# A change to a kernel

A Trainium2 kernel in raw Bass. Each change is traced through the code before it is run; then its result is given, and at the end why.

## The inputs

From the reference program:

~~~python
D_MODEL = 1024
BATCH = 1
SEQ = 512
DEPTH = 2
GRID_W = 64
CTX_LEN = 256
N_MIXERS = 2
N_LAYERS_A = (DEPTH + N_MIXERS - 1) // N_MIXERS
N_LAYERS_B = DEPTH // N_MIXERS
N_MOD = 6
NORM_EPS = 1e-6
CHUNK = 128
GMLP_WIDTH = 2 * D_MODEL
GMLP_GROUP_CH = 128
GMLP_GROUPS = GMLP_WIDTH // GMLP_GROUP_CH
LN_EPS = 1e-5
RWKV_HEAD = 64
RWKV_HEADS = D_MODEL // RWKV_HEAD
DECAY_LORA = 64
AAA_LORA = 64
GATE_LORA = 160
GN_EPS = 64e-5
N_DIR = 2
N_GROUPS = 4
EXPERTS_PER_GROUP = 8
N_EXPERTS = N_GROUPS * EXPERTS_PER_GROUP
EXPERT_HIDDEN = 512
TOP_K = 2
MOE_BLOCK = 128
HEAD_DIM = 64
BLOCK = 128
A_HEADS = 8
A_KV_HEADS = 2
A_WINDOW = 128
B_HEADS = 8
B_CONFIGS = ((128, 1), (512, 4), (2048, 16))
NUM_BUCKETS = 32
MAX_DISTANCE = 2048
C_HEADS = 16
C_Q_RANK = 256
C_KV_RANK = 128
C_NOPE = 64
C_ROPE = 32
C_V = 64
ROPE_THETA = 10000.0
EPS = 1e-6
A_WIDTH = A_HEADS * HEAD_DIM
A_KV_WIDTH = A_KV_HEADS * HEAD_DIM
B_WIDTH = B_HEADS * HEAD_DIM
AB_WIDTH = A_WIDTH + B_WIDTH
def setup_inputs(seed=0):
    out = dict(first_inputs(seed))
    for name, value in second_inputs(seed + 1).items():
        if name != "x":
            out[name + "_2"] = value
    return out
def setup_inputs(seed=0):
    import zlib
    import numpy as np
    out = dict(_drawn_inputs(seed))
    spreads = {}
    factors = {'ga_b_in': 4.689,
     'ga_ln_g': 3.171,
     'ga_ln_b': 8.0,
     'ga_b_out': 4.057,
     'rw_w1': 6.46,
     'rw_w2': 7.443,
     'rw_a1': 2.755,
     'rw_k_k': 2.849,
     'rw_ln_g': 2.81,
     'rw_ln_b': 8.0,
     'moe_b_grp': 4.407,
     'moe_b_exp': 7.235,
     'norm_w_2': 8.0,
     'ab_sinks_2': 8.0,
     'c_q_norm_2': 8.0,
     'c_kv_norm_2': 8.0,
     'final_norm_2': 2.817}
    for name, (base, spread) in spreads.items():
        noise = np.random.default_rng([zlib.crc32(name.encode()), seed]).standard_normal(out[name].shape)
        drawn = base * np.exp(spread * noise) if base else spread * noise
        out[name] = jnp.asarray(drawn.astype(out[name].dtype))
    for name, factor in factors.items():
        out[name] = (out[name] * factor).astype(out[name].dtype)
    return out
~~~

## The kernel

This version passes the check below. Parts that the changes do not touch are left out, as marked.

~~~python
from contextlib import ExitStack, contextmanager
import numpy as np
import concourse.bass as bass
from concourse import mybir
P = 128
F32 = mybir.dt.float32
I32 = mybir.dt.int32
U32 = mybir.dt.uint32
ALU = mybir.AluOpType
ACT = mybir.ActivationFunctionType
AX = mybir.AxisListType.X
D = 1024
KD = D // P
T = 512
TC = 256
NT = T // P
NTA = (T + TC) // P
TA = T + TC
# ... lines 19 to 22 left out
HALF = 512
# ... lines 24 to 26 left out
def signals(nc, names, soft=None):
    soft = soft or {}
    with ExitStack() as held:
        sems = [soft[n] if n in soft else held.enter_context(nc.semaphore(n)) for n in names.split()]
        hard = [s for n, s in zip(names.split(), sems) if n not in soft]
        yield sems
        with nc.Block() as block:
# ... lines 34 to 37 left out
            if len(hard) < len(sems):
# ... lines 39 to 44 left out
class Chain:
    def __init__(self, eng, sem):
        self.eng, self.sem, self.n = eng, sem, 0
# ... lines 48 to 54 left out
def rows(ap, offset, n, parts=P):
    return bass.AP(tensor=ap.tensor, offset=ap.offset + offset, ap=[[0, parts], [1, n]])
def side_by_side(parts):
    where, cols, at = {}, [], 0
# ... lines 59 to 67 left out
def scan_constants():
    i, j = np.meshgrid(np.arange(P), np.arange(P), indexing="ij")
    at, to = np.meshgrid(np.arange(P) % CHUNK, np.arange(CHUNK), indexing="ij")
    parts = {
        "head_ones": i // 64 == j // 64, "head_pick": i[:, :2] // 64 == j[:, :2], "ident64": at == to,
        "lt0": at < to, "le0": at <= to, "lt1": at > to, "le1": at >= to,
        "scan_keep": np.tile((np.arange(TA) % CHUNK != 0), (P, 1)),
    }
    size, n = 2, 0
# ... lines 77 to 85 stand in the diff
def blocks_beyond(nt):
    return 2 * -(-(nt * P - CAP) // ROWS)
WHERE, CONST = constants()
ONES = WHERE["ones"][0]
SCAN_WHERE, SCAN_CONST = scan_constants()
class Core:
    def __init__(self, nc, held, ins):
        self.nc, self.ins = nc, ins
        sb = lambda name, shape, dt=F32: held.enter_context(nc.sbuf_tensor(name, shape, dt))
        self.x = sb("x_tokens", [P, NTA, D])
        self.const = sb("const_cols", [P, CONST.shape[1]])
        self.ps = held.enter_context(nc.psum_tensor("banks", [P, 8, HALF], F32))
        self.calls = 0
        self.soft = {n: held.enter_context(nc.semaphore(n)) for n in
                     "cols_in params_in pos_in x_in x_in0 x_in1 y_out y_out0 y_out1 back_in0 back_in1".split()}
        self.y_rows = nc.dram_tensor("y_rows", [E * CAP + blocks_beyond(NTA) * ROWS, D], F32, kind="Internal").ap()
        self.mods = nc.dram_tensor("mods", [2, 2, NMOD, D], F32, kind="Internal").ap()
    def c(self, name, parts=P):
        at, n = WHERE[name]
# ... lines 105 to 110 left out
    return bass.AP(tensor=ins["ada_b"].tensor, offset=ins["ada_b"].offset + (layer * NMOD + m0) * D + j * QW, ap=[[0, 2], [D, m1 - m0], [1, QW]])
def load_start(core, c_cols):
    nc, ins = core.nc, core.ins
    FIRST = 2
    with ExitStack() as held:
        sb = lambda name, shape, dt=F32: held.enter_context(nc.sbuf_tensor(name, shape, dt))
# ... lines 117 to 120 left out
        sems = held.enter_context(signals(nc, "c_in const_in x_loaded silu_done c_turned c_ready cleared bias_in w_in0 w_in1 product added scaled stored dve_chain"))
        c_in, const_in, x_loaded, silu_done, c_turned, c_ready, cleared, bias_in, w_in0, w_in1, product, added, scaled, stored, chain_s = sems
# ... lines 123 to 177 left out
def norm_turn(core, tiles, gains, shifts, eps, hT, keep=None, loads=None, router=None):
# ... lines 179 to 185 left out
    with ExitStack() as held:
        sb = lambda name, shape, dt=F32: held.enter_context(nc.sbuf_tensor(f"{name}_{tag}", shape, dt))
# ... lines 188 to 193 left out
        sems = held.enter_context(signals(nc, "spread_in squared rooted rstd_ready scaled h_ready turned moved_low moved_high dve_chain act_chain"))
        spread_in, squared, rooted, rstd_ready, scaled, h_ready, turned, moved_low, moved_high, chain_s, act_s = sems
        if keep is not None:
            keep, kept = keep
        with nc.Block() as block:
# ... lines 199 to 208 left out
            def _(act):
# ... lines 210 to 215 left out
                for j, t in enumerate(tiles):
# ... lines 217 to 219 left out
                    act.wait_ge(turned, 2 * j + 2)
# ... lines 221 to 223 left out
            def _(dve):
# ... lines 225 to 230 left out
                def evacuate(j):
                    dve.wait_ge(turned, 2 * j + 1)
                    dve.tensor_copy(hT[:, 0:4, tiles[j] * P:(tiles[j] + 1) * P],
                                    core.ps[:, 2 * (j % 2), :].rearrange("p (k c) -> p k c", k=4)).then_inc(moved_low, 1)
                for j, t in enumerate(tiles):
                    if j >= deep:
                        dve.wait_ge(turned, 2 * (j - deep + 1))
# ... lines 238 to 249 left out
            def _(pe):
# ... lines 251 to 259 left out
                for j in range(n):
# ... lines 261 to 264 left out
                    for half in range(2):
# ... lines 266 to 268 left out
                        last.then_inc(turned, 1)
# ... lines 270 to 275 left out
def gmlp(core, hT, c_cols):
# ... lines 277 to 283 left out
    with ExitStack() as held:
        sb = lambda name, shape, dt=F32: held.enter_context(nc.sbuf_tensor(name, shape, dt))
# ... lines 286 to 308 left out
        flat = hT[:, :, :].rearrange("p k t -> p (k t)")
        b_o, gt_l, gt_c = (flat[:, n * D:(n + 1) * D] for n in range(3))
        sems = held.enter_context(signals(nc, "consts_in ln_g_in ln_b_in cols_in w0_in w1_in v_sum v_biased v_done u_sum u_done ws_turned ws_ready dve_chain varied rooted zeros_set y_cleared mod_cleared mod_bias_in ada_in0 ada_in1 ada_in2 ada_in3 ada_used mod_added mod_scaled mod_stored", core.soft))
        consts_in, ln_g_in, ln_b_in, cols_in, w0_in, w1_in, v_sum, v_biased, v_done, u_sum, u_done, ws_turned, ws_ready, chain_s, varied, rooted, zeros_set, y_cleared, mod_cleared, mod_bias_in, ada_in0, ada_in1, ada_in2, ada_in3, ada_used, mod_added, mod_scaled, mod_stored = sems
# ... lines 313 to 318 left out
        with nc.Block() as block:
# ... lines 320 to 355 left out
            def _(pool):
# ... lines 357 to 361 left out
                pool.dma_start(beyond, zeros[:, :].unsqueeze(1).to_broadcast([P, beyond.shape[1], HALF // 2])).then_inc(y_cleared, 16)
# ... lines 363 to 482 left out
        sems = held.enter_context(signals(nc, "mixed multiplied wo_in0 wo_in1 out_sum added rows_in dve_chain2"))
# ... lines 484 to 541 left out
E = 32
EG = 8
NG = 4
F = 512
# ... lines 546 to 550 left out
def moe(core, layer, nt):
# ... lines 552 to 554 left out
    with ExitStack() as held:
        sb = lambda name, shape, dt=F32: held.enter_context(nc.sbuf_tensor(f"{name}_{layer}", shape, dt))
# ... lines 557 to 586 left out
        with nc.sbuf_tensor(f"h_turned_{layer}", [P, KD, tl], F32) as hT:
# ... lines 588 to 594 left out
def route(core, layer, nt, nb, br, weights, index, home, beyond, load_third):
    nc = core.nc
    nbb = blocks_beyond(nt)
    more = nbb // 2
    with ExitStack() as held:
        sb = lambda name, shape, dt=F32: held.enter_context(nc.sbuf_tensor(f"{name}_{layer}", shape, dt))
# ... lines 601 to 607 left out
        both = sb("both", [P, nt + 1, E])
# ... lines 609 to 622 left out
        per = lambda ap, n: ap.unsqueeze(2).to_broadcast([P, nt, n])
        over = lambda ap, n: ap.unsqueeze(1).to_broadcast([P, nt, n])
        flat = lambda ap: ap.rearrange("p a t -> p (a t)")
        with nc.Block() as block:
# ... lines 627 to 630 left out
            def _(pe):
                pe.wait_ge(chosen, 1)
                sums = core.ps[:, 1, 0:(nt + 1) * E].rearrange("p (t e) -> p t e", e=E)
# ... lines 634 to 648 left out
            def _(dve):
# ... lines 650 to 688 left out
                where, moved, blk, first, got, row = (slot[:, n, :] for n in range(6))
# ... lines 690 to 718 left out
def experts(core, layer, h_rows, y_rows, index, wgu, wd, gate_src, up_src, down_src, gu_in, down_in, beyond, xb, next_gu, next_d):
    nc = core.nc
    ps = core.ps
    X_LOW, X_HIGH, GU, H, Y = 0, 1, 2, 5, 6
# ... lines 723 to 725 left out
    with ExitStack() as held:
        sb = lambda name, shape, dt=F32: held.enter_context(nc.sbuf_tensor(f"{name}_{layer}", shape, dt))
# ... lines 728 to 735 left out
        x_in, y_stored = [x_in0, x_in1], [y_stored0, y_stored1]
# ... lines 737 to 876 left out
def experts_beyond(core, layer, nt, h_rows, y_rows, index, beyond, xb, next_gu, next_d, wgu, wd, gate_src, up_src, down_src):
    nc, ps = core.nc, core.ps
    X, GU, H, Y = 0, 1, 2, 3
# ... lines 880 to 884 left out
        sb = lambda name, shape, dt=F32: held.enter_context(nc.sbuf_tensor(f"{name}_b{layer}", shape, dt))
# ... lines 886 to 961 left out
        sb = lambda name, shape, dt=F32: held.enter_context(nc.sbuf_tensor(f"{name}_{layer}", shape, dt))
# ... lines 963 to 993 left out
DIRS = 2
# ... lines 995 to 999 left out
LEVELS = 6
PARAMS = ("mu0", "mu1", "mu2", "mu3", "mu4", "mu5", "w0_0", "w0_1", "a0_0", "a0_1", "k_k", "k_a", "r_k", "one_less_k_a")
SQRT_E = float(np.exp(-0.5))
class Turns:
    def __init__(self, names):
        self.names, self.done = names, 0
    def of(self, name, rnd):
        return rnd * len(self.names) + self.names.index(name) + 1
    def mark(self, ins, sem, name):
        assert self.names[self.done % len(self.names)] == name, (name, self.names[self.done % len(self.names)])
        self.done += 1
        ins.then_inc(sem, 1)
# ... lines 1012 to 1017 left out
    for _ in steps:
        pass
def rwkv(core, layer):
    nc, ins = core.nc, core.ins
    with ExitStack() as held:
        sb = lambda name, shape, dt=F32: held.enter_context(nc.sbuf_tensor(name, shape, dt))
        dram = lambda name, shape: nc.dram_tensor(name, shape, F32, kind="Internal").ap()
        r_dram, k_dram = dram("r_channels", [KD, P, TA]), dram("k_channels", [KD, P, TA])
        v_dram, y_dram = dram("v_rows", [TA, D]), dram("y_rows_rwkv", [T, D])
# ... lines 1027 to 1033 left out
        with nc.sbuf_tensor("h_turned_rwkv", [P, KD, TA], F32) as hT:
# ... lines 1035 to 1039 left out
def projections(core, hT, params, tw, ta, tg, tg2, r_dram, k_dram, v_dram, x_parked):
    nc, ins = core.nc, core.ins
    ps = core.ps
    HT2 = TA // 2
    with ExitStack() as held:
        sb = lambda name, shape, dt=F32: held.enter_context(nc.sbuf_tensor(name, shape, dt))
# ... lines 1046 to 1060 left out
        with nc.Block() as block:
# ... lines 1062 to 1087 left out
            def _(act):
# ... lines 1089 to 1095 left out
                for i, (kind, n, m, half) in enumerate(SUMS):
# ... lines 1097 to 1099 left out
                    width = HALF if kind == "v" else HT2
                    act.activation(stage[:, i % 4, 0:width], ps[:, i % 8, 0:width], ACT.Copy).then_inc(moved, 1)
# ... lines 1102 to 1106 left out
                    act.dma_start(dst, stage[:, i % 4, 0:width]).then_inc(stored[i % 4], 16)
# ... lines 1108 to 1167 left out
class Counted:
    PER = {}
    def use(self, sems, i):
        self.s, self.i = sems, i
    def wait(self, eng, name, n):
        eng.wait_ge(self.s[name], self.i * self.PER[name] + n)
    def wait_before(self, eng, name):
        if self.i:
            eng.wait_ge(self.s[name], self.i * self.PER[name])
class PrepareRoom:
    def __init__(self, core, held, c_, params, tw, ta, bonus, r_dram, k_dram, v_dram):
        self.core, self.c_, self.params, self.tw, self.ta, self.bonus = core, c_, params, tw, ta, bonus
        self.r_dram, self.k_dram, self.v_dram = r_dram, k_dram, v_dram
        sb = lambda name, shape: held.enter_context(core.nc.sbuf_tensor(name, shape, F32))
        scratch = core.x[:, :, :].rearrange("p t d -> p (t d)")
        self.r, self.k, self.kk, self.kk2, self.km0, self.km1, self.mod0, self.mod1 = \
            (scratch[:, n * TA:(n + 1) * TA] for n in range(8))
        self.cum, self.e_neg = sb("decay_sum", [P, DIRS, TA]), sb("exp_minus_cum", [P, DIRS, TA])
        self.lg, self.a = sb("log_decay", [P, DIRS, TA]), sb("a_gate", [P, DIRS, TA])
        self.tot = sb("decay_whole", [P, DIRS, CHUNKS])
        self.norm = sb("kk_norm", [P, NTA, 2])
        self.tiny = sb("kk_tiny", [P, 1])
        self.w2, self.a2 = sb("lora_w2", [P, P]), sb("lora_a2", [P, P])
        self.pc = sb("params_here", [P, len(PARAMS)])
class Prepare(Counted):
    PER = {"k_in": 16, "r_in": 16, "lora_in": 32, "v_in": 16, "cols_ready": 1, "lora_sum": 8, "sig_done": 8, "kk_ready": 1, "kk_scaled": 1,
# ... lines 1194 to 1196 left out
    def __init__(self, room, sems, c, to):
        self.m, self.to = room, to
        self.use(sems, c)
# ... lines 1200 to 1214 left out
        s, ps, H2 = self.s, self.m.core.ps, TA // 2
# ... lines 1216 to 1233 left out
        for half in range(2):
# ... lines 1235 to 1248 left out
        s, ps, H2, pc = self.s, self.m.core.ps, TA // 2, self.m.pc
# ... lines 1250 to 1252 left out
        for n, (dst, at) in enumerate(((self.m.lg, 6), (self.m.a, 8))):
# ... lines 1254 to 1289 left out
    def on_vector(self, dve):
        s, ps, H2, b, pc = self.s, self.m.core.ps, TA // 2, self.to, self.m.pc
# ... lines 1292 to 1294 left out
        tiles = lambda ap: ap.rearrange("p (t c) -> p t c", c=P)
# ... lines 1296 to 1302 left out
        for z in range(DIRS):
            self.wait(dve, "sig_done", 2 * z + 2)
            dve.tensor_tensor_scan(self.m.cum[:, z, :], self.m.c_("scan_keep"), self.m.lg[:, z, :], 0.0, ALU.mult, ALU.add).then_inc(s["scanned"], 1)
# ... lines 1306 to 1324 left out
        for half in range(2):
# ... lines 1326 to 1357 left out
        tiles = lambda ap: ap.rearrange("p (t c) -> p t c", c=P)
# ... lines 1359 to 1378 left out
            yield
class Scan(Counted):
    PER = {"state_set": 1, "stepped": 11, "state": 22, "read": 8, "y_added": 16, "y_turned": 1, "y_moved": 1, "y_stored": 16}
    CTX, LAT = list(range(2 * NT, 2 * NTA)), list(range(2 * NT))
# ... lines 1383 to 1390 stand in the diff
        self.wait(sp, "y_moved", 1)
        sp.dma_start(self.y_dram.rearrange("(t p) d -> p t d", p=P)[:, :, self.i * P:(self.i + 1) * P], self.y_tokens[:, :, :]).then_inc(self.s["y_stored"], 16)
    def on_tensor(self, pe):
        s, ps, b, S, NC, row = self.s, self.core.ps, self.b, self.S, self.NC, self.ROW
        shared = self.read_bank == 3
        self.wait_before(pe, "y_moved")
        for j in range(CHUNKS):
            if j:
                self.wait(pe, "state", DIRS * min(j, CHUNKS - 1))
            else:
                self.wait(pe, "state_set", 1)
                pe.wait_ge(self.f_whole, 3 * self.i + 2)
            if j == NC:
                pe.wait_ge(self.f_whole, 3 * self.i + 3)
            if shared and j > NC:
                self.wait(pe, "y_added", DIRS * (j - NC))
# ... lines 1407 to 1412 left out
            if j >= NC:
                if not shared and j > NC:
                    self.wait(pe, "y_added", DIRS * (j - NC))
# ... lines 1416 to 1422 left out
        self.wait(pe, "y_added", DIRS * 2 * NT)
# ... lines 1424 to 1427 left out
    def on_vector(self, dve):
        s, ps, b, S, NC = self.s, self.core.ps, self.b, self.S, self.NC
        shared = self.read_bank == 3
        dve.memset(S[:, :, :, :], 0.0).then_inc(s["state_set"], 1)
        for j in range(CHUNKS):
            if shared and j >= NC:
                self.wait(dve, "read", j - NC + 1)
            if j < CHUNKS - 1:
                self.wait(dve, "stepped", j + 1)
                for z in range(DIRS):
                    ch = self.ORDER[z][j]
                    dve.scalar_tensor_tensor(S[:, z, (j + 1) % 2, :], ps[:, 3, z * CHUNK:(z + 1) * CHUNK], b["E"][:, z, ch:ch + 1], b["G"][:, z, ch, :],
                                             ALU.mult, ALU.add).then_inc(s["state"], 1)
            if j >= NC:
                self.wait(dve, "read", j - NC + 1)
                if j > NC:
                    self.wait(dve, "y_added", DIRS * (j - NC))
                for z in range(DIRS):
                    ch = self.ORDER[z][j]
                    at = b["Y"][:, ch * CHUNK:(ch + 1) * CHUNK]
                    from_ = slice(HALF // 2 + z * CHUNK, HALF // 2 + (z + 1) * CHUNK)
                    dve.tensor_tensor(at, ps[:, self.read_bank, from_], at, ALU.add).then_inc(s["y_added"], 1)
# ... lines 1450 to 1456 stand in the diff
    PAIRS = [(4, 5), (0, 1), (2, 3)]
    with ExitStack() as held:
        sb = lambda name, shape, dt=F32: held.enter_context(nc.sbuf_tensor(name, shape, dt))
        con = sb("scan_masks", [P, SCAN_CONST.shape[1]])
# ... lines 1461 to 1466 left out
        outs = [{
            "F": sb(f"state_factor{q}", [P, DIRS, CHUNKS, CHUNK]), "G": sb(f"state_addend{q}", [P, DIRS, CHUNKS, CHUNK]),
            "Q": sb(f"state_reader{q}", [P, DIRS, T]), "E": sb(f"exp_kept{q}", [P, DIRS, CHUNKS]),
            "Y": sb(f"y_channels{q}", [P, T]),
        } for q in range(2)]
        c_ = lambda name, n=1: con[:, SCAN_WHERE[name][0]:SCAN_WHERE[name][0] + n * SCAN_WHERE[name][1]]
# ... lines 1473 to 1484 stand in the diff
        PE = Turns(["XA", "XM", "P2"] + [x for n in lv for x in [f"Z{n}_0", f"Z{n}_1", f"XX{n}_0", f"XX{n}_1"] + beside[n]]
                   + ["WU", "Q", "G", "YC", "F"])
        DVE = Turns(["XA_0", "XA_1", "XM_0", "XM_1", "MR_0", "MR_1"] + [x for n in lv for x in [f"XX{n}_0", f"XX{n}_1"] + (["RB"] if n == 1 else [])]
                    + ["WU_1", "QG"])
        ACTS = Turns(["L_0", "L_1"] + [x for n in lv for x in [f"Z{n}_0", f"Z{n}_1"] + (beside[n] if n > 1 else [])] + ["WU_0", "YC", "F"])
        POOL = Turns([f"LQ{n}_{h}" for n in lv for h in range(2)])
        named = held.enter_context(signals(nc, " ".join(["products by_dve by_act by_pool f_whole const_in"] + list(Scan.PER) + list(Prepare.PER))))
        products, by_dve, by_act, by_pool, f_whole, const_in = named[:6]
        scan_s = dict(zip(Scan.PER, named[6:6 + len(Scan.PER)]))
# ... lines 1494 to 1500 stand in the diff
        quads = [(h, cc) for h in range(2) for cc in range(2)]
        to_row = lambda h, cc: row[cc ^ h]
        from_row = lambda h, cc: row[cc ^ h ^ 1]
        by_dir = lambda ap: ap.rearrange("p (z t) c -> p z t c", z=DIRS)
        both = lambda name, n, w: c_(name, n).rearrange("p (z c) -> p z c", z=DIRS)[:, :, 0:w].unsqueeze(2).to_broadcast([P, DIRS, 2, w])
# ... lines 1506 to 1511 stand in the diff
            def _(sp):
                sp.dma_start(con[:, :], ins["scan_const"]).then_inc(const_in, 16)
                prepare[0].load(sp, products, 0)
                for c in range(KD):
# ... lines 1516 to 1520 left out
                scan[KD - 1].wait(sp, "y_stored", 16)
            @block.tensor
            def _(pe):
# ... lines 1524 to 1526 left out
                for R, (c, rnd, pair) in enumerate(rounds):
# ... lines 1528 to 1539 left out
                        prepare[c].wait(pe, "set_ready", 1)
                    wait(by_act, ACTS, "YC", 1)
                    for u, (z, ti) in enumerate(units):
                        for h, cc in quads:
                            last = pe.matmul(ps[to_row(h, cc), 4 * h + 1, u * CHUNK:(u + 1) * CHUNK], b["AR"][row[h], z, pair[ti], 0, inner[cc]],
# ... lines 1545 to 1551 stand in the diff
                    PE.mark(last, products, "XM")
                    if rnd == 0:
                        prepare[c].wait(pe, "ar_ready", 2)
                    wait(by_act, ACTS, "F", 1)
                    for u, (z, ti) in enumerate(units):
                        for h, cc in quads:
                            last = pe.matmul(fours(ps[row[cc], 4 * h + 2, u * P:u * P + wide]), b["K"][row[h], z, part(ti, cc)],
                                             b["AR"][row[h], z, pair[ti], 0:ar, inner[cc]], start=True, stop=True)
                    PE.mark(last, products, "P2")
                    for n in lv:
                        X = XI if n == 1 else XX
# ... lines 1563 to 1572 stand in the diff
                        if rnd == 0 and n < 5:
                            next(ahead, None)
                        for h in range(2):
# ... lines 1576 to 1587 stand in the diff
                            wait(by_dve, DVE, "MR_1")
                            if lat:
                                for u, (z, ti) in enumerate(units):
                                    for h, cc in quads:
                                        last = pe.matmul(ps[row[cc], 4 * h + 2, u * CHUNK:(u + 1) * CHUNK], b["B"][row[h], z, part(ti, cc)],
# ... lines 1593 to 1596 left out
                        if n == 2:
                            wait(by_dve, DVE, "RB")
# ... lines 1599 to 1601 left out
                        if n == 3:
# ... lines 1603 to 1605 left out
                            wait(by_act, ACTS, "TA")
# ... lines 1607 to 1609 left out
                        if n == 4:
                            if rnd == 0:
                                prepare[c].wait(pe, "v_in", 16)
                            wait(by_act, ACTS, "TK")
# ... lines 1614 to 1616 left out
                                                     b["V"][row[cc], pair[ti], h * 64:(h + 1) * 64], start=True, stop=True)
                            PE.mark(last, products, "MV")
                        next(behind, None)
                        if (rnd == 0 and n < 5) or (rnd == 1 and n in (2, 3)):
                            next(ahead, None)
# ... lines 1622 to 1631 stand in the diff
                        next(ahead, None)
                    wait(by_act, ACTS, "WU_0")
                    wait(by_dve, DVE, "WU_1")
                    if lat:
# ... lines 1636 to 1664 left out
                    if rnd == 2:
                        late = ahead
                run(scan[KD - 1].on_tensor(pe))
            @block.vector
# ... lines 1669 to 1675 stand in the diff
                    b, out = sets[c % 2], outs[c % 2]
                    if rnd == 0:
                        ahead = prepare[c + 1].on_vector(dve) if c + 1 < KD else nothing
                        behind = scan[c - 1].on_vector(dve) if c else nothing
                        prepare[c].wait(dve, "exps_done", 6)
                        dve.tensor_copy(out["E"][:, :, :], b["E"][:, :, :])
                    lat = pair[0] < NT
# ... lines 1683 to 1693 stand in the diff
                        DVE.mark(dve.tensor_tensor(by_dir(MR[h][:, :, :, :].rearrange("p u a c -> p u (a c)")[:, :, 0:wide]),
                                                   by_dir(fours(ps[:, 4 * h + 2, :], P)[:, :, 0:wide]), both("lt0", 4, wide), ALU.mult), by_dve, f"MR_{h}")
                    if rnd == 0:
                        next(late, None)
                        next(ahead, None)
# ... lines 1699 to 1711 stand in the diff
                                for h in range(2):
                                    last = dve.tensor_tensor(by_dir(RB[h][:, :, :]), by_dir(fours(ps[:, 4 * h + 2, low])), upto, ALU.mult)
                                DVE.mark(last, by_dve, "RB")
                            else:
# ... lines 1716 to 1737 left out
            def _(act):
                copy = lambda dst, src: act.activation(dst, src, ACT.Copy)
                run(prepare[0].on_scalar(act))
                for R, (c, rnd, pair) in enumerate(rounds):
# ... lines 1742 to 1746 left out
                    for h in range(2):
                        if R:
                            act.wait_ge(by_pool, POOL.of(f"LQ{last_lv}_{h}", R - 1))
                        for cc in range(2):
                            last = copy(L[h][row[1 - cc], :, :], fours(ps[row[cc], 4 * h, low]))
                        ACTS.mark(last, by_act, f"L_{h}")
# ... lines 1753 to 1759 stand in the diff
                            need("TA")
                            from_h = lambda h: ps[:, 2, :].rearrange("p (u h c) -> p u h c", u=4, h=2)[:, :, h, :]
                            copy(AM[1][:, :, 0, :], from_h(1))
                            for cc in range(2):
# ... lines 1764 to 1777 left out
                        if rnd == 2 and n == 5 and c:
                            scan[c - 1].on_scalar(act)
                    need("WU")
                    ACTS.mark(copy(WU[:, :, :, 0, :], ps[:, 1, :].rearrange("p (u a c) -> p u a c", u=4, a=2)), by_act, "WU_0")
# ... lines 1782 to 1787 stand in the diff
                            last = copy(at, fours(ps[:, 4 * cc + 1, 0:2 * CHUNK]))
                        ACTS.mark(last, by_act, "YC")
                    else:
                        ACTS.skip(act, by_act, "YC")
# ... lines 1792 to 1795 left out
                    ACTS.mark(last, by_act, "F")
                    if rnd < 2:
                        next(ahead, None)
                scan[KD - 1].on_scalar(act)
            @block.gpsimd
# ... lines 1801 to 1807 stand in the diff
                    at = outs[c % 2]["F"][:, :, 2 * pair[0]:2 * pair[1] + 2, :]
                    pool.tensor_tensor(at, at, c_("ident64").unsqueeze(1).unsqueeze(1).to_broadcast([P, DIRS, 4, CHUNK]), ALU.add).then_inc(f_whole, 1)
                for R, (c, rnd, pair) in enumerate(rounds):
                    if rnd == 0:
                        ahead = prepare[c + 1].on_pool(pool) if c + 1 < KD else nothing
                    for n in lv:
                        for h in range(2):
                            pool.wait_ge(by_act, ACTS.of(f"L_{h}", R))
# ... lines 1816 to 1821 left out
def rwkv_out(core, layer, tg, tg2, bonus, v_dram, y_dram, x_parked):
    nc, ins, ps = core.nc, core.ins, core.ps
    HEADS = 2 * KD
    with ExitStack() as held:
        sb = lambda name, shape, dt=F32: held.enter_context(nc.sbuf_tensor(name, shape, dt))
# ... lines 1827 to 1838 left out
        per = lambda ap: ap.unsqueeze(2).to_broadcast([P, HEADS, 64])
        with nc.Block() as block:
            @block.sync
            def _(sp):
# ... lines 1843 to 1846 left out
                for t in range(NT):
# ... lines 1848 to 1850 left out
                    sp.dma_start(y[:, t % 2, :], y_dram[t * P:(t + 1) * P, :]).then_inc(y_in[t % 2], 16)
# ... lines 1852 to 1898 left out
            def _(dve):
                do = Chain(dve, chain_s)
                def normed(t):
                    Y, V = y[:, t % 2, :], v[:, t % 2, :]
# ... lines 1903 to 1920 left out
                for t in range(NT):
                    Y, V = y[:, t % 2, :], v[:, t % 2, :]
                    dve.wait_ge(gate_sum, t + 1)
                    dve.tensor_tensor(Y.rearrange("p (h n) -> p h n", h=2), Y.rearrange("p (h n) -> p h n", h=2), ps[:, 0:2, :], ALU.mult).then_inc(y_ready, 1)
# ... lines 1925 to 1962 left out
def norm_in_place(core, gain, dst=None):
# ... lines 1964 to 1966 left out
        sb = lambda name, shape, dt=F32: held.enter_context(nc.sbuf_tensor(f"{name}_{tag}", shape, dt))
# ... lines 1968 to 2000 left out
def attention(core, tag, units, w, w_out, w_in):
    nc, ps = core.nc, core.ps
    n = len(units)
    SLOTS, SUMS, TURNS, OUTS = 4, 4, 4, 6
    with ExitStack() as held:
        sb = lambda name, shape, dt=F32: held.enter_context(nc.sbuf_tensor(f"{name}_{tag}", shape, dt))
# ... lines 2007 to 2010 left out
        sems = held.enter_context(signals(nc, "scores_sum scored max_ready probs_ready probs_turned pt_ready pv_sum o_ready dve_chain"))
        scores_sum, scored, max_ready, probs_ready, probs_turned, pt_ready, pv_sum, o_ready, chain_s = sems
        width = lambda i: units[i][1].shape[1]
        with nc.Block() as block:
# ... lines 2015 to 2018 left out
            def _(pe):
                for i in range(0, n + 4, 2):
# ... lines 2021 to 2025 left out
                    for m in (i, i + 1):
                        if m < n:
                            q, k = units[m][0], units[m][1]
                            pe.matmul(ps[:, m % SUMS, 0:width(m)], q, k, start=True, stop=True).then_inc(scores_sum, 1)
# ... lines 2030 to 2047 left out
            def _(dve):
                do = Chain(dve, chain_s)
                for i in range(n + 5):
                    if i < n:
# ... lines 2052 to 2057 left out
                        dve.tensor_tensor_reduce(x, ps[:, i % SUMS, 0:width(i)], bias, scale, NEG if sink is None else sink, ALU.add, ALU.max, accum_out=m).then_inc(scored, 1)
# ... lines 2059 to 2061 left out
                    if 0 <= j < n:
# ... lines 2063 to 2067 left out
                        dve.tensor_scalar(units[j][6], ps[:, OUTS + j % 2, 0:HD], inv, None, ALU.mult).then_inc(o_ready, 1)
            @block.scalar
            def _(act):
                for i in range(n + 2):
                    j = i - 2
                    if 0 <= j < n:
# ... lines 2074 to 2076 left out
                        act.activation(pT[:, j % 4, 0:width(j)], ps[:, TURNS + j % 2, 0:width(j)], ACT.Copy).then_inc(pt_ready, 1)
# ... lines 2078 to 2083 left out
def gated_out(core, tag, o, z, w, w_in):
    nc, ps = core.nc, core.ps
    with ExitStack() as held:
        sb = lambda name, shape, dt=F32: held.enter_context(nc.sbuf_tensor(f"{name}_{tag}", shape, dt))
        oT = sb("o_turned", [P, 2, KD, P])
        s = held.enter_context(signals(nc, "gated turned low high out_sum added"))
        gated, turned, low, high, out_sum, added = s
        with nc.Block() as block:
            @block.tensor
            def _(pe):
                def turn(t):
                    pe.wait_ge(gated, t + 1)
                    for half in range(2):
# ... lines 2097 to 2099 left out
                        last.then_inc(turned, 1)
                turn(0)
                for t in range(NT):
                    pe.wait_ge(low, t + 1)
                    pe.wait_ge(high, t + 1)
# ... lines 2105 to 2115 left out
            def _(act):
                for t in range(NT):
                    if t >= 2:
                        act.wait_ge(out_sum, 2 * (t - 1))
                    act.wait_ge(turned, 2 * t + 2)
                    act.activation(oT[:, t % 2, 4:8, :].rearrange("p k c -> p (k c)"), ps[:, 1, :], ACT.Copy).then_inc(high, 1)
            @block.vector
            def _(dve):
                def move(t):
                    dve.wait_ge(turned, 2 * t + 1)
                    dve.tensor_copy(oT[:, t % 2, 0:4, :].rearrange("p k c -> p (k c)"), ps[:, 0, :]).then_inc(low, 1)
# ... lines 2127 to 2142 left out
def window_layer(core):
    nc, ins, ps = core.nc, core.ins, core.ps
    with ExitStack() as held:
        sb = lambda name, shape, dt=F32: held.enter_context(nc.sbuf_tensor(name, shape, dt))
# ... lines 2147 to 2152 left out
        with nc.sbuf_tensor("h_turned_ab", [P, KD, T], F32) as hT:
# ... lines 2154 to 2156 left out
        units = []
# ... lines 2158 to 2171 left out
def window_inputs(core, hT, qT, kT, v, z, bias, sinks, e_dram):
    nc, ins, ps = core.nc, core.ins, core.ps
    with ExitStack() as held:
        sb = lambda name, shape, dt=F32: held.enter_context(nc.sbuf_tensor(name, shape, dt))
# ... lines 2176 to 2197 left out
        with nc.Block() as block:
# ... lines 2199 to 2254 left out
            def _(act):
                for i, (n, kind, at, cols, dst) in enumerate(SUMS):
                    act.wait_ge(product, i + 1)
                    if n in (1, 3) and kind == "ch":
                        for half in range(2):
                            own = slice(64 * half, 64 * half + 64)
# ... lines 2261 to 2276 left out
def latent_layer(core):
    nc, ins, ps = core.nc, core.ins, core.ps
    with ExitStack() as held:
        sb = lambda name, shape, dt=F32: held.enter_context(nc.sbuf_tensor(name, shape, dt))
# ... lines 2281 to 2284 left out
        with (nc.sbuf_tensor("h_turned_c", [P, KD, T], F32) as hT, nc.sbuf_tensor("c_w_first", [P, KD, C_FIRST], F32) as wc,
# ... lines 2286 to 2291 left out
        units = []
# ... lines 2293 to 2302 left out
    nc, ins, ps = core.nc, core.ins, core.ps
    HF = ROPE // 2
    with ExitStack() as held:
        sb = lambda name, shape, dt=F32: held.enter_context(nc.sbuf_tensor(name, shape, dt))
# ... lines 2307 to 2505 left out
def build(nc, ins, out):
    with ExitStack() as held:
        core = Core(nc, held, ins)
        with nc.sbuf_tensor("c_cols", [P, KD, STRIP], F32) as c_cols, nc.sbuf_tensor("h_turned_gmlp", [P, KD, TA], F32) as hT:
# ... lines 2510 to 2541 left out
~~~

## The check

Each version is built for the chip and then run in the instruction-level simulator with its race detector on. The run must end, and the outputs must be finite and agree with the reference within bounds. A version can fail by a data race, a semaphore race, a deadlock, NaN or inf, wrong values, a read of memory that it has not written, or a refusal by the build. The simulator fills memory that was never written with NaN and refuses most reads of bytes that still belong to an earlier tile.

## Change 1, to the kernel above

~~~diff
--- before.py
+++ after.py
@@ -77,9 +77,7 @@
     while size <= CHUNK:
         quarter = (at // size == to // size) & (at % size >= size // 2) & (to % size < size // 2)
         turned = (at // size == to // size) & (to % size >= size // 2) & (at % size < size // 2)
-        parts[f"q1_{n}"], parts[f"q0_{n}"] = turned, quarter
-        if n == 0:
-            parts["x0"], parts["x1"] = quarter, turned
+        parts[f"q0_{n}"], parts[f"q1_{n}"] = quarter, turned
         size, n = 2 * size, n + 1
     return side_by_side(parts)
 CHUNK = 64
@@ -1383,8 +1381,9 @@
     ORDER = [CTX + LAT, CTX[::-1] + LAT[::-1]]
     NC = len(CTX)
     ROW = [slice(0, 64), slice(64, 128)]
-    def __init__(self, core, c, sems, b, S, f_whole, y_tokens, y_dram, read_bank):
-        self.core, self.b, self.S, self.f_whole, self.y_tokens, self.y_dram = core, b, S, f_whole, y_tokens, y_dram
+    def __init__(self, core, c, sems, b, S, f_whole, y_dram, read_bank):
+        self.core, self.b, self.S, self.f_whole, self.y_dram = core, b, S, f_whole, y_dram
+        self.y_tokens = b["Y"][:, :].rearrange("p (t c) -> p t c", c=P)
         self.read_bank = read_bank
         self.use(sems, c)
     def store(self, sp):
@@ -1450,7 +1449,6 @@
             yield
     def on_scalar(self, act):
         self.wait(act, "y_turned", 1)
-        self.wait_before(act, "y_stored")
         act.activation(self.y_tokens[:, :, :].rearrange("p t c -> p (t c)"), self.core.ps[:, 3, :], ACT.Copy).then_inc(self.s["y_moved"], 1)
 def recurrence(core, params, tw, ta, bonus, r_dram, k_dram, v_dram, y_dram):
     nc, ins, ps = core.nc, core.ins, core.ps
@@ -1473,12 +1471,13 @@
         two = lambda name, shape: [sb(f"{name}{h}", shape) for h in range(2)]
         RB, MR = two("r_by_b", [P, 4, CHUNK]), two("m_and_rk", [P, 4, 2, CHUNK])
         L, LQ = two("l_rows", [P, 4, CHUNK]), two("l_quarters", [P, LEVELS - 1, 4, CHUNK])
-        XI, XX, Z = two("inverse_of_pairs", [P, 2, 4, CHUNK]), two("inverse_both_ways", [P, 2, 4, CHUNK]), two("step", [P, 4, CHUNK])
+        XI, XX = two("inverse_of_pairs", [P, DIRS, 2, 2, CHUNK]), two("inverse_both_ways", [P, DIRS, 2, 2, CHUNK])
+        Z = {n: two(f"step{n}_", [P, 4, CHUNK]) for n in range(2, LEVELS)}
         AM = two("a_and_mv", [P, 4, 2, CHUNK])
+        Z[1] = [AM[h][:, 0:2, :, :].rearrange("p u a c -> p (u a) c") for h in range(2)]
         WU = sb("w_and_u", [P, 4, 2, 2, CHUNK])
         Bk, Kk = sb("b_tokens", [P, 4, P]), sb("k_tokens", [P, 4, P])
         state = sb("state", [P, DIRS, 2, CHUNK])
-        y_tokens = sb("y_two_heads", [P, NT, P])
         lv = range(1, LEVELS)
         last_lv = LEVELS - 1
         beside = {1: ["RB"], 2: ["TA"], 3: ["TB", "TK"], 4: ["MV"], 5: []}
@@ -1494,7 +1493,7 @@
         prepare_s = dict(zip(Prepare.PER, named[6 + len(Scan.PER):]))
         room = PrepareRoom(core, held, c_, params, tw, ta, bonus, r_dram, k_dram, v_dram)
         prepare = [Prepare(room, prepare_s, c, sets[c % 2]) for c in range(KD)]
-        scan = [Scan(core, c, scan_s, outs[c % 2], state, f_whole, y_tokens, y_dram, 3 if c < KD - 1 else 7) for c in range(KD)]
+        scan = [Scan(core, c, scan_s, outs[c % 2], state, f_whole, y_dram, 3 if c < KD - 1 else 7) for c in range(KD)]
         nothing = iter(())
         units = [(z, ti) for z in range(DIRS) for ti in range(2)]
         row = inner = [slice(0, 64), slice(64, 128)]
@@ -1506,6 +1505,14 @@
         upto = c_("lt0", 4).rearrange("p (z a c) -> p z a c", z=DIRS, a=2)[:, :, 1, :].unsqueeze(2).to_broadcast([P, DIRS, 2, CHUNK])
         fours = lambda ap, w=CHUNK: ap.rearrange("p (u c) -> p u c", c=w)
         low, high = slice(0, 4 * CHUNK), slice(4 * CHUNK, 8 * CHUNK)
+        half = CHUNK // 2
+        turned = lambda z, ti: (1 - z) * 2 + ti
+        def own_half(ap, zz, n):
+            return ap.rearrange("p (b a s) -> p b a s", a=2, s=2 ** n)[:, :, zz, :]
+        def own_halves(ap, n, apart, width):
+            s = 2 ** n
+            return bass.AP(tensor=ap.tensor, offset=ap.offset, ap=[ap.ap[0], [apart + s, DIRS], [2 * s, width // (2 * s)], [1, s]])
+        packed = lambda ap, n: ap.rearrange("p (z b s) -> p z b s", z=DIRS, s=2 ** n)
         rounds = [(c, rnd, pair) for c in range(KD) for rnd, pair in enumerate(PAIRS)]
         with nc.Block() as block:
             @block.sync
@@ -1545,7 +1552,8 @@
                                              b["B"][row[h], z, part(ti, cc)], start=True, stop=True)
                     PE.mark(last, products, "XA")
                     wait(by_dve, DVE, "QG", 1)
-                    for u, (z, ti) in enumerate(units):
+                    for z, ti in units:
+                        u = turned(z, ti)
                         for h, cc in quads:
                             last = pe.matmul(ps[from_row(h, cc), 4 * h, u * CHUNK:(u + 1) * CHUNK], b["B"][row[h], z, part(ti, cc)],
                                              b["AR"][row[h], z, pair[ti], 0, inner[cc]], start=True, stop=True)
@@ -1563,10 +1571,14 @@
                         for h in range(2):
                             wait(by_dve, DVE, f"XA_{h}" if n == 1 else f"XX{n - 1}_{h}")
                             wait(by_pool, POOL, f"LQ{n}_{h}")
-                            for u in range(4):
+                            for u, (z, ti) in enumerate(units):
                                 for cc in range(2):
-                                    last = pe.matmul(ps[from_row(h, cc), 4 * h + 1, u * CHUNK:(u + 1) * CHUNK], LQ[h][to_row(h, cc), n - 1, u, :],
-                                                     X[h][to_row(h, cc), 0, u, :], start=True, stop=True)
+                                    factor, x = LQ[h][to_row(h, cc), n - 1, turned(z, ti), :], X[h][to_row(h, cc), z, 0, ti, :]
+                                    if n == 1:
+                                        last = pe.matmul(ps[from_row(h, cc), 4 * h + 1, u * CHUNK:(u + 1) * CHUNK], factor, x, start=True, stop=True)
+                                    else:
+                                        sums = ps[from_row(h, cc), 4 * h + 1, u * half:(u + 1) * half].rearrange("p (b s) -> p b s", s=2 ** n)
+                                        last = pe.matmul(sums, factor, own_half(x, z, n), start=True, stop=True)
                             PE.mark(last, products, f"Z{n}_{h}")
                         if rnd == 0 and n == 1:
                             next(late, None)
@@ -1576,12 +1588,20 @@
                             if n == 1:
                                 wait(by_dve, DVE, f"XM_{h}")
                             wait(by_act, ACTS, f"Z{n}_{h}")
-                            for u in range(4):
+                            for u, (z, ti) in enumerate(units):
                                 for cc in range(2):
-                                    here = from_row(h, cc)
+                                    here, x, step = from_row(h, cc), X[h][from_row(h, cc), 1 - z, 1, ti, :], Z[n][h][from_row(h, cc), u, :]
+                                    own, other = z * 4 + ti, (1 - z) * 4 + 2 + ti
+                                    if n == 1:
+                                        pe.matmul(ps[to_row(h, cc), 4 * h, own * CHUNK:(own + 1) * CHUNK], x, step, start=True, stop=True)
+                                        last = pe.matmul(ps[here, 4 * h, other * CHUNK:(other + 1) * CHUNK], step, x, start=True, stop=True)
+                                        continue
+                                    sums = lambda rows_, q: ps[rows_, 4 * h + 1, 4 * CHUNK + q * half:4 * CHUNK + (q + 1) * half].rearrange("p (b s) -> p b s", s=2 ** n)
                                     if n < last_lv:
-                                        pe.matmul(ps[to_row(h, cc), 4 * h, u * CHUNK:(u + 1) * CHUNK], X[h][here, 1, u, :], Z[h][here, u, :], start=True, stop=True)
-                                    last = pe.matmul(ps[here, 4 * h + 1, (4 + u) * CHUNK:(5 + u) * CHUNK], Z[h][here, u, :], X[h][here, 1, u, :], start=True, stop=True)
+                                        pe.matmul(sums(to_row(h, cc), own), x, own_half(step, z, n), start=True, stop=True)
+                                    else:
+                                        other = (1 - z) * 2 + ti
+                                    last = pe.matmul(sums(here, other), step, own_half(x, 1 - z, n), start=True, stop=True)
                             PE.mark(last, products, f"XX{n}_{h}")
                         if n == 1:
                             wait(by_dve, DVE, "MR_0")
@@ -1622,10 +1642,10 @@
                     for h in range(2):
                         wait(by_dve, DVE, f"XX{last_lv}_{h}")
                     wait(by_act, ACTS, "MV")
-                    for u in range(4):
+                    for u, (z, ti) in enumerate(units):
                         for h, cc in quads:
                             here = from_row(h, cc)
-                            last = pe.matmul(ps[row[cc], 4 * h + 1, u * P:(u + 1) * P], XX[h][here, 1, u, :],
+                            last = pe.matmul(ps[row[cc], 4 * h + 1, u * P:(u + 1) * P], XX[h][here, 1 - z, 1, ti, :],
                                              AM[h][here, u, :, :].rearrange("p a c -> p (a c)"), start=True, stop=True)
                     PE.mark(last, products, "WU")
                     if rnd == 0:
@@ -1669,7 +1689,9 @@
             def _(dve):
                 dve.wait_ge(const_in, 16)
                 for h in range(2):
-                    dve.tensor_copy(XI[h][:, :, :, :].rearrange("p a u c -> p (a u) c"), c_("ident64").unsqueeze(1).to_broadcast([P, 8, CHUNK]))
+                    dve.tensor_copy(XI[h][:, :, :, :, :].rearrange("p z a t c -> p (z a t) c"), c_("ident64").unsqueeze(1).to_broadcast([P, 8, CHUNK]))
+                    for n in range(2, LEVELS):
+                        dve.memset(Z[n][h][:, :, :], 0.0)
                 run(prepare[0].on_vector(dve))
                 late = nothing
                 for R, (c, rnd, pair) in enumerate(rounds):
@@ -1683,11 +1705,11 @@
                     wide = 2 * CHUNK if lat else CHUNK
                     for h in range(2):
                         dve.wait_ge(products, PE.of("XA", R))
-                        DVE.mark(dve.copy_predicated(by_dir(XI[h][:, 0, :, :]), both("x0", 2, CHUNK).bitcast(U32), by_dir(fours(ps[:, 4 * h + 1, low]))),
+                        DVE.mark(dve.copy_predicated(XI[h][:, :, 0, :, :], both("q0_0", 2, CHUNK).bitcast(U32), by_dir(fours(ps[:, 4 * h + 1, low]))),
                                  by_dve, f"XA_{h}")
                     for h in range(2):
                         dve.wait_ge(by_act, ACTS.of(f"L_{h}", R))
-                        DVE.mark(dve.copy_predicated(by_dir(XI[h][:, 1, :, :]), both("q1_0", 2, CHUNK).bitcast(U32), by_dir(fours(ps[:, 4 * h, low]))),
+                        DVE.mark(dve.copy_predicated(XI[h][:, :, 1, :, :], both("q0_0", 2, CHUNK).bitcast(U32), by_dir(fours(ps[:, 4 * h, low]))),
                                  by_dve, f"XM_{h}")
                     for h in range(2):
                         dve.wait_ge(products, PE.of("P2", R))
@@ -1699,13 +1721,16 @@
                     for n in lv:
                         for h in range(2):
                             dve.wait_ge(products, PE.of(f"XX{n}_{h}", R))
-                            if n < last_lv:
-                                sums = ps[:, 4 * h:4 * h + 2, :].rearrange("p b (a c) -> p (b a) c", a=2)[:, 0::3, :]
-                                flat = lambda X: X[h][:, :, :, :].rearrange("p a u c -> p a (u c)")
+                            if n == 1:
+                                flat = lambda X: X[h][:, :, :, :, :].rearrange("p z a t c -> p (z a t c)")
+                                step = dve.tensor_tensor(flat(XX), ps[:, 4 * h, :], flat(XI), ALU.add)
+                            elif n < last_lv:
+                                x = own_halves(XX[h][:, 0, 0, 0, :], n, 4 * CHUNK, 4 * CHUNK)
+                                step = dve.tensor_tensor(x, packed(ps[:, 4 * h + 1, high], n), x, ALU.add)
                             else:
-                                sums = ps[:, 4 * h + 1, high]
-                                flat = lambda X: X[h][:, 1, :, :].rearrange("p u c -> p (u c)")
-                            DVE.mark(dve.tensor_tensor(flat(XX), sums, flat(XI if n == 1 else XX), ALU.add), by_dve, f"XX{n}_{h}")
+                                x = own_halves(XX[h][:, 0, 1, 0, :], n, 4 * CHUNK, 2 * CHUNK)
+                                step = dve.tensor_tensor(x, packed(ps[:, 4 * h + 1, 4 * CHUNK:6 * CHUNK], n), x, ALU.add)
+                            DVE.mark(step, by_dve, f"XX{n}_{h}")
                         if n == 1:
                             if lat:
                                 dve.wait_ge(products, PE.of("RB", R))
@@ -1753,7 +1778,11 @@
                     for n in lv:
                         for h in range(2):
                             need(f"Z{n}_{h}")
-                            ACTS.mark(copy(Z[h][:, :, :].rearrange("p u c -> p (u c)"), ps[:, 4 * h + 1, low]), by_act, f"Z{n}_{h}")
+                            if n == 1:
+                                step = copy(Z[n][h][:, :, :].rearrange("p u c -> p (u c)"), ps[:, 4 * h + 1, low])
+                            else:
+                                step = copy(own_halves(Z[n][h][:, 0, :], n, 2 * CHUNK, 2 * CHUNK), packed(ps[:, 4 * h + 1, 0:2 * CHUNK], n))
+                            ACTS.mark(step, by_act, f"Z{n}_{h}")
                         if rnd == 0 and n < 5:
                             next(ahead, None)
                         if n == 2:
@@ -1782,6 +1811,8 @@
                     if rnd < 2:
                         next(ahead, None)
                     need("YC")
+                    if rnd == 1 and c >= 2:
+                        act.wait_ge(scan_s["y_stored"], 16 * (c - 1))
                     if pair[0] < NT:
                         for cc in range(2):
                             at = out["Y"][:, pair[0] * P:(pair[1] + 1) * P].rearrange("p (t a c) -> p t a c", a=2, c=CHUNK)[:, :, cc, :]
@@ -1801,7 +1832,7 @@
             def _(pool):
                 pool.wait_ge(const_in, 16)
                 run(prepare[0].on_pool(pool))
-                quarters = lambda n: c_(f"q1_{n}", 2).rearrange("p (z c) -> p z c", z=DIRS).unsqueeze(2).to_broadcast([P, DIRS, 2, CHUNK])
+                quarters = lambda n: c_(f"q0_{n}", 2).rearrange("p (z c) -> p z c", z=DIRS).unsqueeze(2).to_broadcast([P, DIRS, 2, CHUNK])
                 def whole_factor(R):
                     c, rnd, pair = rounds[R]
                     pool.wait_ge(by_act, ACTS.of("F", R))
~~~

### Trace

1. The hunks in order.
- `scan_constants`: the mask order becomes q0_n, q1_n; x0 and x1 go.
- `Scan.__init__`: `y_tokens` becomes a view of `b["Y"]`. `on_scalar` loses its wait on `y_stored`.
- `recurrence` buffers: XI and XX become [P, z, a, t, c]; Z gets one pair per level 2..5; `Z[1]` is a view of AM; `y_two_heads` goes.
- New helpers: `turned`, `own_half`, `own_halves`, `packed`.
- PE: XM goes to slot `turned(z, ti)`; Z and XX sums for n>=2 are 32 columns wide; XX1 moves wholly into bank 4h; WU reads the new slot.
- DVE: memsets of Z, new masks, new adds. ACT: new Z copies and a wait on `y_stored`. Pool: masks from q0_n.

2. Masks. `c_("q0_0", 2)` spans q0_0 then q1_0, so slot 0 is quarter and slot 1 turned. For a=0 the slot is direction z, which matches the old x0, x1. Does a=1 need the opposite? Formerly direction 0 had q1_0. Now XM puts direction 0 at `turned(0, ti)` = 2+ti, slot 1, whose mask is q1_0. Direction 1 is at slot 0 with q0_0. Same masks per direction. L copies bank 4h slot for slot, so LQ is also in turned slots, and `quarters` gives direction 0 q1_n as before. The loop runs sizes 2 to 64, n=0..5, which covers levels 1..5.

3. Level 1. Z1 uses `LQ[..turned(z, ti)]` and `X[..z, 0, ti]`: same direction. XX1: own = z*4+ti, other = (1-z)*4+2+ti. For (0,0): 0 and 6; (0,1): 1 and 7; (1,0): 4 and 2; (1,1): 5 and 3. All eight 64-column slots of bank 4h are written, on both row halves as cc runs. DVE adds `ps[:, 4 * h, :]`, 512 columns, to flat XI, in order z, a, t, c. Slot 6 is z=1, a=1, t=0, where direction 0 is kept turned. Agrees.

4. Do the half widths drop nonzero values? At n=2, s=4. Direction 0: LQ has k in first halves and m in second halves. X0 is block diagonal in blocks of 4, so row k in a first half reaches only first-half columns: `own_half(x, 0, n)`. Direction 1 mirrors it with zz=1. Thus Z has only the own half. For a=0, the product x.T @ step has the columns of step, again half z. For a=1, step.T @ x takes rows m of x in second halves, so columns in half 1-z, which is `own_half(x, 1 - z, n)`. Nothing nonzero is dropped.

5. Packing. Z at n=2: u*32 for u=0..3, 128 columns; `packed` gives z=2, b=16, s=4. `own_halves(Z, 2, 128, 128)` gives steps [132,2], [8,16], [1,4]; the last element is 132+120+3=255, inside 256. XX at n=2: own or other 0..7 times 32 from column 256 ends at 512. The DVE pattern is [260,2], [8,32], [1,4], last 260+248+3=511. n=5: other=(1-z)*2+ti, columns 256..384; the view starts at column 128, steps [288,2], [64,2], [1,32], last 128+288+64+31=511. The z=0 run stays in 128..255 and the z=1 run in 384..511, both a=1. WU then reads `XX[h][here, 1 - z, 1, ti, :]`, direction z turned, as the old a=1 read did.

6. The other halves of Z: XX for n>=2 passes all 64 columns of step as the stationary operand, including columns ACT never writes. Who writes those bytes? `dve.memset(Z[n][h][:, :, :], 0.0)` for n in 2..5. Each level has its own buffer, so another level cannot soil them. ACT's first Z2 copy needs product Z2_h, which needs by_dve XX1_h, a later DVE instruction. The memset is thus ahead of both the copy and the PE read. Inf or NaN from unwritten bytes is closed off.

7. `Z[1]` inside AM: AM[h] columns 0..255. Could the Z1 copy destroy AM while WU of round R-1 reads it? ACT needs Z1_h of round R, issued on PE after WU of R-1, and the Trainium skill's TensorE page states that matmuls complete in program order. Could AM's TA copy overwrite Z1 before XX1 reads it? It follows `need("TA")`; PE issues TA at n=2, after XX1_0 and XX1_1. Closed the same way. WU reads both a parts, written later by TA and MV; some of those copies are unprinted, but they had to supply every operand already.

8. Banks. XX1 in bank 4h overwrites XM. Its readers are DVE XM_h (PE waits on it at n=1) and ACT L_h, which precedes Z1_h on ACT, also waited. DVE XX1 reads bank 4h; PE's next Z2_h waits on XX1_h. For n>=2, Z at 4h+1 low and XX at 4h+1 high share a bank: PE waits by_act Zn_h before XXn_h, and by_dve XXn_h before Z(n+1)_h. Are the high columns of banks 0 and 4 held by anything else meanwhile? The prepare products' banks are left out. The old code already had PE write bank 4h at XX1..XX4, so no reader of that bank could be unordered against those writes; a value kept in the high half across XX1 is not shown.

9. In-place XX on DVE: level n reads what level n-1 wrote, with a PE product waited between, and that product waits for by_dve XX(n-1). The read after write has its semaphore. Both tensor_tensor inputs start at partition 0 and only one is PSUM; the patterns have three free dims. The half-width matmuls have 32 columns, contiguous output and strided input. Legal.

10. y in Y. DVE's adds finish before PE's `wait(pe, "y_added", 16)`, PE turns Y into bank 3, and ACT writes Y after y_turned. The next ACT write of the same Y is YC of c+2, first at rnd 1 since pair (4,5) is skipped. The new wait at c=2 is y_stored >= 16, store 0; at c=7 it is 96, stores 0..5. Could store c-1 feed that count? It needs y_moved from `scan[c - 1].on_scalar` at rnd 2 of c, after this wait on ACT. So the count is exact. At the end, stores 6 and 7 may overlap, from different buffers to different columns; sp waits for 128, which needs all of both. Could the earlier wait hang? y_moved of c-2 comes at rnd 2 of c-1, well before. Lines 1516 to 1520 of sp are left out; prepare[c] must be loaded during c-1, so its loop is expected to have reached the store.

11. Space. Z goes from 2048 to 8192 bytes; y_two_heads frees 2048 and x0/x1 512: net +3584. Visible buffers with inferred set shapes: x 24576, con 7944, outs 37056, room 25804, sets about 55488, locals 48128, together 198996. Outer tw, ta, tg, tg2, params add about 10.7 KB, and the sizes of const_cols and bonus are unprinted, against about 212,800. It is close, and the total cannot be formed; nothing printed shows an overflow.

12. Weighing. Layout, masks, half columns and waits all agree. The riskiest new access is the ACT write of Y against the store still reading it, closed by `act.wait_ge(scan_s["y_stored"], 16 * (c - 1))`. What is left is space and the unprinted users of banks 0 and 4. The forecast is a pass, with a build refusal for space as the first alternative.

Verdict before the run: it passes the check (chance of passing: 80 in 100).

### Result

The version failed with a data race.

~~~text
PsumBankConflict: PSUM bank conflict (core 0): PE WRITE(banks) and the earlier PE WRITE(banks) both use PSUM bank 0, partitions 64-95, and nothing orders them: the earlier instruction is PE instruction #7001 and engine PE is only synchronized with PE instructions through #6990. PSUM collision: two Tensor Engine matmuls from different row tiles (stationary operands at SBUF partitions 64 and 0, tiling mode 64x64) write the same PSUM bank quadrant (partitions 64-127 and 64-127) without ordering. The PE array runs different row tiles of one tiling mode concurrently; on trn2 this is NRT error 1004 (PSUM_COLLISION) at 4 or more fp32 columns per matmul and silently wrong sums at 1-2 columns.
Prior Instruction I-11883 :  PE Matmult out=[dt.float32@banks_set+262528:[[4096, 64], [1, 64]]] in=[dt.float32@inverse_of_pairs0_set+33152:[[512, 64], [1, 64]], dt.float32@a_and_mv0_set+32768:[[512, 64], [1, 64]]] start_tensor_calc=True stop_tensor_calc=True tile_size=(64, 64) tile_position=(64, 64) 
Current Instruction I-11884 :  PE Matmult out=[dt.float32@banks_set+262144:[[4096, 64], [1, 64]]] in=[dt.float32@a_and_mv0_set:[[512, 64], [1, 64]], dt.float32@inverse_of_pairs0_set+384:[[512, 64], [1, 64]]] start_tensor_calc=True stop_tensor_calc=True tile_size=(64, 64) tile_position=(0, 64) 
~~~

## Trying a fix

In bank 0, I-11883 has its stationary operand at partition 64 and writes partitions 64-127 at column 384. I-11884 has its at partition 0 and writes the same partitions at column 0. These are, for z=0, ti=0, h=0, the `other` product of cc=0 and the `own` product of cc=1. `other` stays on rows `here`; `own` crosses to `to_row`. Each quadrant of a bank holding both thus gets two row tiles, and queue order does not separate them. The lines that set it off put `other` into bank 4 * h at n == 1; the new `sums` repeats the slip in bank 4 * h + 1 for n=2 to 4. A repair has to part the two kinds by bank, as before the change: `own` in 4 * h, `other` in 4 * h + 1. Semaphores between single products would need many marks.

~~~diff
--- before.py
+++ after.py
@@ -1592,15 +1592,13 @@
                                 for cc in range(2):
                                     here, x, step = from_row(h, cc), X[h][from_row(h, cc), 1 - z, 1, ti, :], Z[n][h][from_row(h, cc), u, :]
-                                    own, other = z * 4 + ti, (1 - z) * 4 + 2 + ti
+                                    own, other = z * 2 + ti, (1 - z) * 2 + ti
                                     if n == 1:
                                         pe.matmul(ps[to_row(h, cc), 4 * h, own * CHUNK:(own + 1) * CHUNK], x, step, start=True, stop=True)
-                                        last = pe.matmul(ps[here, 4 * h, other * CHUNK:(other + 1) * CHUNK], step, x, start=True, stop=True)
+                                        last = pe.matmul(ps[here, 4 * h + 1, (4 + other) * CHUNK:(5 + other) * CHUNK], step, x, start=True, stop=True)
                                         continue
-                                    sums = lambda rows_, q: ps[rows_, 4 * h + 1, 4 * CHUNK + q * half:4 * CHUNK + (q + 1) * half].rearrange("p (b s) -> p b s", s=2 ** n)
+                                    sums = lambda rows_, bank, at: ps[rows_, bank, at:at + half].rearrange("p (b s) -> p b s", s=2 ** n)
                                     if n < last_lv:
-                                        pe.matmul(sums(to_row(h, cc), own), x, own_half(step, z, n), start=True, stop=True)
-                                    else:
-                                        other = (1 - z) * 2 + ti
-                                    last = pe.matmul(sums(here, other), step, own_half(x, 1 - z, n), start=True, stop=True)
+                                        pe.matmul(sums(to_row(h, cc), 4 * h, own * half), x, own_half(step, z, n), start=True, stop=True)
+                                    last = pe.matmul(sums(here, 4 * h + 1, 4 * CHUNK + other * half), step, own_half(x, 1 - z, n), start=True, stop=True)
                             PE.mark(last, products, f"XX{n}_{h}")
                         if n == 1:
@@ -1723,12 +1721,12 @@
                             dve.wait_ge(products, PE.of(f"XX{n}_{h}", R))
                             if n == 1:
-                                flat = lambda X: X[h][:, :, :, :, :].rearrange("p z a t c -> p (z a t c)")
-                                step = dve.tensor_tensor(flat(XX), ps[:, 4 * h, :], flat(XI), ALU.add)
-                            elif n < last_lv:
-                                x = own_halves(XX[h][:, 0, 0, 0, :], n, 4 * CHUNK, 4 * CHUNK)
-                                step = dve.tensor_tensor(x, packed(ps[:, 4 * h + 1, high], n), x, ALU.add)
+                                sums = ps[:, 4 * h:4 * h + 2, :].rearrange("p b (a c) -> p (b a) c", a=2)[:, 0::3, :].rearrange("p a (z s) -> p a z s", z=DIRS)
+                                flat = lambda X: X[h][:, :, :, :, :].rearrange("p z a t c -> p a z (t c)")
+                                step = dve.tensor_tensor(flat(XX), sums, flat(XI), ALU.add)
                             else:
-                                x = own_halves(XX[h][:, 0, 1, 0, :], n, 4 * CHUNK, 2 * CHUNK)
-                                step = dve.tensor_tensor(x, packed(ps[:, 4 * h + 1, 4 * CHUNK:6 * CHUNK], n), x, ALU.add)
+                                for a in range(0 if n < last_lv else 1, 2):
+                                    x = own_halves(XX[h][:, 0, a, 0, :], n, 4 * CHUNK, 2 * CHUNK)
+                                    at = 4 * CHUNK * a
+                                    step = dve.tensor_tensor(x, packed(ps[:, 4 * h + a, at:at + 2 * CHUNK], n), x, ALU.add)
                             DVE.mark(step, by_dve, f"XX{n}_{h}")
                         if n == 1:
~~~

Each quadrant of banks 4 * h and 4 * h + 1 now receives one row tile per XX step, and the waits on XM, Z and XX order the steps, in the banks used before the change. For n=2 to 4 the add becomes two DVE instructions with one mark on the last, so counts hold; no buffer grows. The new views keep three free dimensions. The main risk is another fault later in the run that this early stop hid. Chance of passing: 80 in 100.

The patched version passed the check.

The pass bears out that two row tiles in one bank and quadrant, as reported at the level-1 XX step, were the fault; the check found no other fault in the patched version. The "has to" of the try is too strong: all products of one row tile, then a wait for their completion, then those of the other would also meet the rule. The patch cures it without an extra wait, keeping the half widths and the new slot order. It gives up the single-bank sums and, at levels 2 to 4, the single add. Levels 2 to 4 were never run unmended, so that part of the cause rests on the printed lines; the patched version was not run on a chip.

## Why change 1 failed

The rule is in the message and on the Trainium skill's PSUM page: two TensorE writes from different row tiles of one tiling mode into one bank and quadrant need ordering, and disjoint columns do not supply it. Before the change, the `to_row` products went to bank `4 * h` and the `here` products to `4 * h + 1`. Each quadrant so had one row tile within XX.

The same page measured error 1004 at four or more fp32 columns; these matmuls have 64. On the chip the failing version would be exposed to that error.

The trace in hindsight. Step 8 went wrong. It says "For n>=2, Z at 4h+1 low and XX at 4h+1 high share a bank" and checks only PE against ACT and DVE, as if the matmuls within one XX group could not collide. Step 3 had the fact in hand: "All eight 64-column slots of bank 4h are written, on both row halves as cc runs". It never set the operand rows beside the output rows.

Step 7's program-order argument concerns SBUF and may stand there, but it gives no safety for PSUM across row tiles. Step 9's "Legal" covers operand shapes only. Step 12 carried the gap on: it said that the waits all agree, called the ACT write of Y the riskiest new access, and left open only space and the unprinted users of banks 0 and 4, while the fault was in printed matmul lines. The sums in steps 3 and 5 hold for the version that the trace read; the patched version places the XX sums in two banks instead.

To carry over. When a change moves the outputs of matmuls that use only part of the array's rows into another PSUM bank, list for each bank and quadrant the start partition of every stationary operand that feeds it; two different row tiles of one tiling mode with nothing that orders them can collide even at disjoint columns.
